# A change to a kernel

A Trainium2 kernel in Tile. Each change is traced through the code before it is run; then its result is given, and at the end why.

## The inputs

From the reference program:

~~~python
D_MODEL = 2048
BATCH = 1
SEQ = 256
DEPTH = 2
CTX_LEN = 256
GRID_W = 64
EPS = 1e-6
SHORT_CONV = 3
A_DK = 128
A_DV = 128
A_HEADS = D_MODEL // 128
A_QK = A_HEADS * A_DK
A_WIDTH = A_HEADS * A_DV
DN_CHUNK = 64
B_WIDTH = D_MODEL
C_WIDTH = D_MODEL
C_GROUPS = D_MODEL // 128
C_CHUNK = 128
D_WIDTH = D_MODEL
D_GROUPS = 4
D_GW = D_WIDTH // D_GROUPS
POOL_RADII = (1, 2, 4, 8)
N_EVEN = (DEPTH + 1) // 2
N_ODD = DEPTH // 2
QKV_W = 2 * A_QK + A_WIDTH
EVEN_SPLITS = (QKV_W, QKV_W + A_WIDTH, QKV_W + A_WIDTH + 4 * A_HEADS,
               QKV_W + A_WIDTH + 4 * A_HEADS + B_WIDTH,
               QKV_W + A_WIDTH + 4 * A_HEADS + 2 * B_WIDTH,
               QKV_W + A_WIDTH + 4 * A_HEADS + 3 * B_WIDTH)
EVEN_COLS = QKV_W + A_WIDTH + 4 * A_HEADS + 4 * B_WIDTH
ODD_SPLITS = (2 * C_WIDTH, 3 * C_WIDTH, 3 * C_WIDTH + D_WIDTH)
ODD_COLS = 3 * C_WIDTH + 2 * D_WIDTH
kernel_name = 'hybrid_deltanet_shortconv_chunkmlp_pool_prefix_dit'
~~~

The reference program's inputs, by name, type and shape:

~~~text
x: float32 [1, 256, 2048]
c: float32 [1, 2048]
ctx: float32 [1, 256, 2048]
c_ctx: float32 [2048]
ada_w: float32 [2, 2048, 6144]
ada_b: float32 [2, 6144]
norm_w: float32 [2, 2048]
e_w_in: float32 [1, 2048, 16448]
e_conv_qkv: float32 [1, 3, 6144]
e_a_log: float32 [1, 2, 16]
e_dt_bias: float32 [1, 2, 16]
e_head_norm: float32 [1, 128]
e_conv_b: float32 [1, 3, 2048]
e_w_out: float32 [1, 4096, 2048]
o_w_in: float32 [1, 2048, 10240]
o_ln_w: float32 [1, 2048]
o_ln_b: float32 [1, 2048]
o_w_s: float32 [1, 16, 128, 128]
o_b_s: float32 [1, 16, 128]
o_pool_w: float32 [1, 4, 512, 512]
o_pool_scale: float32 [1, 2048]
o_w_out: float32 [1, 4096, 2048]
final_norm_w: float32 [2048]
~~~

## The kernel

This version passes the check below. Parts that the changes do not touch are left out, as marked.

~~~python
from contextlib import ExitStack
import numpy as np
import concourse.bass as bass
import concourse.tile as tile
from concourse import mybir
from concourse._compat import with_exitstack
F32 = mybir.dt.float32
BF16 = mybir.dt.bfloat16
F32R = mybir.dt.float32r
I32 = mybir.dt.int32
AF = mybir.ActivationFunctionType
ALU = mybir.AluOpType
PSUM = bass.MemoryType.PSUM
P = 128
D = 2048
KT = 16
NB = (4, 4, 4)
SLOTS = (3, 2)
HEAD = 3
KV = (0, 1, 2)
EPS = 1e-6
NH = 16
ORDER = ((2, 3, 0, 1), (3, 2, 1, 0))
FCUT = (0, 3, 7, 12, 16)
TAIL = (5, 6)
HP = 1
LA = 4
FINK = 2
RATE = (2.5, 0.6, 1.2, 0.4)
LP = (0.0, 0.0, 0.0, 0.0)
CHUNKS = (1, 2, 4, 4, 5)
RADII = (1, 2, 4, 8)
def _blk(w, cols):
    k, n = w.shape
    return np.ascontiguousarray(
        w.reshape(k // P, P, n // cols, cols).transpose(2, 1, 0, 3)
    ).reshape(n // cols, P, (k // P) * cols)
def _col(v):
    return np.ascontiguousarray(v.reshape(-1, P).T)
# ... lines 40 to 108 left out
def body(ctx: ExitStack, tc: tile.TileContext, T, dbg=None):
    nc = tc.nc
    dbg = dbg or {}
    V, S, PE, G = nc.vector, nc.scalar, nc.tensor, nc.gpsimd
    dma = nc.sync.dma_start
    qdma = nc.gpsimd.dma_start
    def pool(name, bufs=1, space=None, stack=ctx, side=None):
        kw = {} if space is None else {"space": space}
        if space is None:
            kw["reuse_waits"] = "tile"
        if side is not None:
            kw["side"] = side
        return stack.enter_context(tc.tile_pool(name=name, bufs=bufs, **kw))
    def tap(name, t):
        if name in dbg:
            dma(dbg[name], t)
# ... lines 125 to 129 left out
    pj = pool("pj", 2, PSUM)
    gp = pool("gp", 4, PSUM)
    cols = const.tile([P, 371], F32, name="cols")
    dma(cols, T["cols"])
    cst = const.tile([P, 578], F32, name="cst")
# ... lines 135 to 140 left out
    hn5 = const.tile([P, 1], F32, name="hn5")
    V.tensor_scalar(hn5, hnorm, 0.5, None, ALU.mult)
    def sigmoid(dst, e, src):
        V.tensor_scalar(dst, src, 0.0, None, ALU.is_ge)
        V.tensor_scalar(e, src, -1.0, None, ALU.mult)
        V.tensor_tensor(e, e, src, ALU.min)
        S.activation(e, e, AF.Exp)
        V.tensor_tensor(dst, dst, e, ALU.max)
        V.tensor_scalar(e, e, 1.0, None, ALU.add)
        V.reciprocal(e, e)
        V.tensor_tensor(dst, dst, e, ALU.mult)
    cs = const.tile([P, KT, 2], F32, name="cs")
    csf = cs.rearrange("p a b -> p (a b)")
    cse = const.tile([P, 2 * KT], F32, name="cse")
# ... lines 155 to 159 left out
    identr = const.tile([P, P], F32R, name="identr")
    mneg = const.tile([P, 2, P], F32R, name="mneg")
    selr = const.tile([P, 64], F32R, name="selr")
# ... lines 163 to 167 left out
    extra = [[], 0]
    tick = [0.0, 0.0, 0, 0.0]
    def wchunk(src, nk, rp=None, hp=None, lp=None, sz=1024, HL=None):
        if extra[0] and hp is None:
            extra[1] += 1
            rp, hp, lp = extra[0][extra[1] % len(extra[0])]
        raw = (rp or wrawp).tile([P, sz], F32, name="raw", tag="raw")
        dma(raw, src)
        H = HL[0] if HL else (hp or whp).tile([P, sz], F32R, name="H", tag="H")
        S.copy(H, raw)
        L = HL[1] if HL else (lp or wlp).tile([P, sz], F32R, name="L", tag="L")
        tick[3] += LP[tick[2]]
        if tick[3] >= 1.0:
            tick[3] -= 1.0
            G.tensor_tensor(L, raw, H, ALU.subtract)
        else:
            V.tensor_tensor(L, raw, H, ALU.subtract)
        tick[1] += tick[0]
        while tick[1] >= 1.0:
            tick[1] -= 1.0
            if tick[2] != 2 or ada_n[0] < 12 * KT + FINK + LA:
                ada_step()
        return [t.rearrange("p (k c) -> p k c", k=nk) for t in (H, L)]
    def proj(src, cols, acts, outs, shared, kts=KT):
        nk = 1024 // cols
        for c in range(kts // nk):
            H, L = wchunk(src[:, c * 1024:(c + 1) * 1024], nk)
            for kk in range(nk):
                k = c * nk + kk
                for n, o in enumerate(outs):
# ... lines 198 to 201 left out
                    for i, (w, t) in enumerate(((wH, 0), (wH, 1), (wL, 0))):
                        for e, a in enumerate(acts):
                            PE.matmul(o[:, e * 256:(e + 1) * 256] if m > 1 else o, w, a[t][:, k, :],
                                      start=st and i == 0 and e == 0, stop=sp and i == 2, skip_group_check=True)
    def projT_n(w, act, n, o, first, last, kks=(0, 1)):
        t = slice(n * P, (n + 1) * P)
        for c, H, L in w:
            for kk in kks:
                xH, xL = act(2 * c + kk)
                st, sp = first and c == w[0][0] and kk == kks[0], last and c == w[-1][0] and kk == kks[-1]
                PE.matmul(o, xH[:, t], H[:, kk, :], start=st, stop=False, skip_group_check=True)
                PE.matmul(o, xH[:, t], L[:, kk, :], start=False, stop=False, skip_group_check=True)
                PE.matmul(o, xL[:, t], H[:, kk, :], start=False, stop=sp, skip_group_check=True)
    def projT(src, act, outs, order, begin=True, end=True, tail=0, slots=()):
        order = list(order)
        groups = [[c] for c in order[:len(order) - tail]] + ([order[len(order) - tail:]] if tail else [])
        for group in groups:
            w = [(c, *wchunk(src[:, c * 1024:(c + 1) * 1024], 2, HL=slots[i] if len(group) > 1 and i < len(slots) else None))
                 for i, c in enumerate(group)]
            ends = (begin and group[0] == order[0], end and group[-1] == order[-1])
            if len(group) == 1:
                for kk in range(2):
                    for n, o in enumerate(outs):
                        projT_n(w, act, n, o, ends[0] and kk == 0, ends[1] and kk == 1, (kk,))
            else:
                for n, o in enumerate(outs):
                    projT_n(w, act, n, o, *ends)
    adap = pool("ada")
    modc = const.tile([P, 64], F32, name="modc")
# ... lines 231 to 233 left out
    def ada_load(u):
        w, col = segs[u // 64][:2]
        k, col = u % KT, col + u // KT % 4 * 512
        araw[u] = adap.tile([P, 512], F32, name="araw", tag="araw", bufs=LA)
        dma(araw[u], w[k * P:(k + 1) * P, col:col + 512])
    def ada_acc(u):
        k, raw = u % KT, araw.pop(u)
        if k == 0:
            aacc[u // KT] = adap.tile([P, 512], F32, name="acc", tag="acc", bufs=2)
            V.tensor_scalar(aacc[u // KT], raw, cs[:, 0, 0:1], None, ALU.mult)
        else:
            V.scalar_tensor_tensor(aacc[u // KT], raw, cs[:, k, 0:1], aacc[u // KT], ALU.mult, ALU.add)
    def ada_fin(s):
        out0, gate = segs[s // 4][2:]
        t = gp.tile([P, 132], F32, name="adc", tag="g")
        for n in range(4):
            PE.matmul(t[32 * n:32 * n + 32, 0:P], ones[:, 0:32], aacc[s][:, n * P:(n + 1) * P], start=True, stop=True)
        ts = adap.tile([P, P], F32, name="ads", tag="ads")
# ... lines 252 to 256 left out
        if gate is not None and s % 4 == 3:
            t = gp.tile([P, P], F32, name="adr", tag="g")
            PE.transpose(t[0:KT], modc[:, out0:out0 + KT], ident)
            r = adap.tile([KT, P], F32, name="arow", tag="ads")
            S.copy(r, t[0:KT])
            dma(rowd[gate].rearrange("(a b) -> a b", a=KT), r)
    ADA_N = 256 + LA + FINK
    def ada_step(n=1):
        for _ in range(max(0, min(n, ADA_N - ada_n[0]))):
            u = ada_n[0]
            if u < 256:
                ada_load(u)
            if LA <= u < 256 + LA:
                ada_acc(u - LA)
            f = u - KT - FINK - LA + 1
            if f >= 0 and f % KT == 0:
                ada_fin(f // KT)
            ada_n[0] += 1
    hx_stack = ExitStack()
    hxp = pool("hx", stack=hx_stack, side="right")
    hxH = hxp.tile([P, KT, 256], F32R, name="hxH")
    hxL = hxp.tile([P, KT, 256], F32R, name="hxL")
    eg, ke, egl, beta, ngc, xb = (const.tile([P, 2, 4, NH], F32, name=n)
                                  for n in ("eg", "ke", "egl", "beta", "ngc", "xb"))
    gHL = const.tile([P, 512], F32R, name="gHL")
    nbr2 = const.tile([P, 2, 4, NH], F32, name="nbr2")
    nzs = const.tile([P, 2, 4, NH], F32, name="nzs")
    ksq = const.tile([P, 4, NH], F32, name="ksq")
    kr2 = const.tile([P, 4, NH], F32, name="kr2")
    yo = const.tile([P, 4, 256], F32, name="yo")
    nrs = const.tile([P, 4, NH], F32, name="nrs")
    conv5 = const.tile([P, 48, 3], F32, name="conv5")
    V.tensor_scalar(conv5, convq.rearrange("p (a b) -> p a b", a=48), 0.5, None, ALU.mult)
    convb_v = convb.rearrange("p (a b) -> p a b", a=16)
    def rsqrt(dst, src):
        n = src.free_size()
        t = rsp.tile([P, 16], F32, name="rst", tag="rst")[:, 0:n]
        y = rsp.tile([P, 16], F32, name="rsy", tag="rsy")[:, 0:n]
        if len(src.shape) == 3:
            t, y = (i.rearrange("p (a b) -> p a b", a=src.shape[1]) for i in (t, y))
        V.tensor_scalar(y.bitcast(I32), src.bitcast(I32), -0.5, float(0x5F3759DF), ALU.mult, ALU.add)
        for i in range(3):
            V.tensor_tensor(t, y, y, ALU.mult)
            V.scalar_tensor_tensor(t, t, -0.5, src, ALU.mult, ALU.mult)
            V.scalar_tensor_tensor(dst if i == 2 else y, t, 1.5, y, ALU.add, ALU.mult)
    def rstd_of(dst, ssq, n):
        V.tensor_scalar(ssq, ssq, 1.0 / n, EPS, ALU.mult, ALU.add)
        rsqrt(dst, ssq)
    def split(dstH, dstL, src):
        S.copy(dstH, src)
        V.tensor_tensor(dstL, src, dstH, ALU.subtract)
    def conv_rows(t, src, w, ctxlen):
        tx = t[:, 0:256].rearrange("p (r w) -> p r w", w=64)
        sx = src[:, 0:256].rearrange("p (r w) -> p r w", w=64)
        V.scalar_tensor_tensor(tx[:, :, 1:], sx[:, :, :-1], w[:, 0:1], tx[:, :, 1:], ALU.mult, ALU.add)
        V.scalar_tensor_tensor(tx[:, :, :-1], sx[:, :, 1:], w[:, 2:3], tx[:, :, :-1], ALU.mult, ALU.add)
        if ctxlen:
            V.scalar_tensor_tensor(t[:, 257:512], src[:, 256:511], w[:, 0:1], t[:, 257:512], ALU.mult, ALU.add)
            V.scalar_tensor_tensor(t[:, 256:511], src[:, 257:512], w[:, 2:3], t[:, 256:511], ALU.mult, ALU.add)
    def conv_silu(cp, dst, src, w, n):
        t = cp.tile([P, n], F32, name="ct", tag="ct")
        S.activation(t, src, AF.Copy, scale=w[:, 1:2])
        conv_rows(t, src, w, n == 512)
        th = cp.tile([P, n], F32, name="cth", tag="cth")
        S.activation(th, t, AF.Tanh)
        V.scalar_tensor_tensor(dst, th, 1.0, t, ALU.add, ALU.mult)
    with ExitStack() as ph1:
        hcp = pool("hc", stack=ph1)
        hcH = hcp.tile([P, KT, 256], F32R, name="hcH")
        hcL = hcp.tile([P, KT, 256], F32R, name="hcL")
        accp = pool("acc", stack=ph1)
        with ExitStack() as ph0:
            tp = pool("tok", stack=ph0)
            tw = pool("tokw", 2, stack=ph0)
            cs32 = tp.tile([P, KT, 32], F32, name="cs32")
# ... lines 332 to 334 left out
            acc = [accp.tile([P, 2, 512], F32, name="kacc", tag=f"kacc{b}") for b in range(6)]
            def ada_cols(j):
                m = gp.tile([P, 264], F32, name="adm", tag="g")
                for c in range(4):
                    raw = wrawp.tile([P, 1024], F32, name="raw", tag="raw")
# ... lines 340 to 343 left out
                ms = tw.tile([P, 256], F32, name="adms", tag="adms")
# ... lines 345 to 350 left out
            mods = tp.tile([P, 2, KT, 2], F32, name="mods")
            b1 = tp.tile([P, KT], F32, name="b1")
            V.tensor_scalar(b1, adab0[:, KT:2 * KT], 1.0, None, ALU.add)
            toks = []
            def load_consts():
                dma(cst, T["consts"][:, 0:578])
                S.copy(identr, ident)
                t = adap.tile([P, 512], F32, name="mn", tag="araw", bufs=LA)[:, 0:256]
                dma(t, T["consts"][:, 578:834])
                S.copy(mneg, t.rearrange("p (a b) -> p a b", a=2))
                S.copy(selr, cst[:, 512:576])
            ssq = tp.tile([P, 4], F32, name="ssq")
            rst = tp.tile([P, 4], F32, name="rst")
            def load_tok(s):
                for n in (2 * s, 2 * s + 1):
                    t = tp.tile([P, D], F32, name=f"tok{n}")
                    dma(t, T[("x", "ctx")[s]][n % 2])
                    toks.append(t)
            def norm_tok(s):
                for n in (2 * s, 2 * s + 1):
                    junk = accp.tile([P, 2, 512], F32, name="junk", tag="kacc5")
                    for e in range(2):
                        S.activation(junk.rearrange("p a b -> p (a b)"), toks[n][:, 1024 * e:1024 * (e + 1)], AF.Square,
                                     accum_out=ssh[:, n, e:e + 1])
                V.reduce_sum(ssq[:, 2 * s:2 * s + 2], ssh[:, 2 * s:2 * s + 2], mybir.AxisListType.X)
                rstd_of(rst[:, 2 * s:2 * s + 2], ssq[:, 2 * s:2 * s + 2], D)
                for q in (slice(0, 512), slice(512, D)):
                    for n in (2 * s, 2 * s + 1):
                        V.tensor_scalar(toks[n][:, q], toks[n][:, q], rst[:, n:n + 1], None, ALU.mult)
            def h_cols(j, srcs=(0, 1)):
                tr = gp.tile([P, 4, P], F32, name="trp", tag="g")
                for s in srcs:
                    aH, aL = ((hxH, hxL), (hcH, hcL))[s]
                    for n in (2 * s, 2 * s + 1):
                        PE.transpose(tr[:, n, :], toks[n][:, j * P:(j + 1) * P], ident)
                    hf = adap.tile([P, 512], F32, name="hf", tag="araw", bufs=LA)[:, 0:256]
                    S.activation(hf, tr[:, 2 * s:2 * s + 2, :].rearrange("p a b -> p (a b)"), AF.Identity,
                                 scale=mods[:, 1, j, s:s + 1], bias=mods[:, 0, j, s:s + 1])
                    split(aH[:, j, :], aL[:, j, :], hf)
            def k_load(e, j):
                return [t[:, 0] for t in wchunk(T["wset"][e, j], 1, rp=k0r, hp=whp, lp=wlp, sz=768)]
            def k_part(w, j, ps, first, last, srcs):
                for n in range(6):
                    wH, wL = (t[:, n * P:(n + 1) * P] for t in w)
                    for i, (w_, t) in enumerate(((wH, 0), (wH, 1), (wL, 0))):
                        for q in srcs:
                            a = ((hxH, hxL), (hcH, hcL))[q]
                            PE.matmul(ps[n][:, q * 256:(q + 1) * 256], w_, a[t][:, j, :],
                                      start=first and i == 0 and q == 0, stop=last and i == 2, skip_group_check=True)
            ssh = tp.tile([P, 4, 2], F32, name="ssh")
# ... lines 401 to 409 left out
            for c, n in enumerate(CHUNKS):
                for e in range(2):
                    pp = [pj.tile([P, 2, 512], F32, name="pj", tag="pj") for _ in range(2)]
                    pg = [gp.tile([P, 512], F32, name="pg", tag="g") for _ in range(2)]
# ... lines 414 to 435 left out
        def row(name):
            return ap.tile([64, 512], F32, name=name)
        def ab_proj():
                nonlocal ab
                wab = ap.tile([P, KT, 64], F32, name="wab")
                dma(wab, T["wab"].rearrange("p (k c) -> p k c", k=KT))
                wHL = ap.tile([P, KT, P], F32R, name="wHL")
                split(wHL[:, :, 0:64], wHL[:, :, 64:128], wab)
                abp = gp.tile([P, 512], F32, name="abps", tag="g")
                for k in range(KT):
                    for t in range(2):
                        for e, a in enumerate(((hxH, hxL), (hcH, hcL))):
                            PE.matmul(abp[:, 256 * e:256 * e + 256], wHL[:, k, :], a[t][:, k, :],
                                      start=k == 0 and t == 0 and e == 0, stop=k == KT - 1 and t == 1,
                                      skip_group_check=True)
                ab, abl = row("ab"), row("a_")
                S.copy(abl, abp[64:128])
                V.tensor_tensor(ab, abp[0:64], abl, ALU.add)
        def ab_rows():
# ... lines 455 to 470 left out
                ea = ap.tile([64, 1], F32, name="ea")
# ... lines 472 to 476 left out
                off = ap.tile([64, 8, 4], F32, name="off")
# ... lines 478 to 492 left out
                gl = ap.tile([64, 4, 2], F32, name="gl")
                glf = gl.rearrange("p c s -> p (c s)")
                V.tensor_copy(glf[D0], c4[D0, :, 3, 15])
                V.tensor_copy(glf[D1], c4[D1, :, 0, 0])
                S.copy(gHL[0:64], gc)
                V.tensor_tensor(gHL[64:128], gc, gHL[0:64], ALU.subtract)
                def v4(t):
                    return t.rearrange("p (c s k) -> p c s k", c=4, s=2)
# ... lines 501 to 506 left out
                V.tensor_copy(kr, w)
                for d, dp in enumerate((D0, D1)):
                    fi, se = d, 1 - d
                    V.tensor_copy(v4(xr)[dp, :, fi, :], v4(w)[dp, :, fi, :])
# ... lines 511 to 519 left out
                for src, dst, o in ((er, eg, 0), (kr, ke, 0), (lr, egl, 0), (br, beta, 16), (ng, ngc, 0), (xr, xb, 0)):
                    t = gp.tile([P, 4, 2, 32], F32, name="rt", tag="g")
                    for n in range(4):
                        PE.transpose(t[:, n].rearrange("p a b -> p (a b)"), src[:, n * P:(n + 1) * P], ident[0:64, 0:64])
                    for d in range(2):
                        V.tensor_copy(dst[:, d], t[:, :, d, o:o + NH])
        cp = pool("cv", 2, stack=ph1)
        ab_proj()
        def finish(b, ps):
            grp, kv, half = b // 4, b // 2 % 2, b % 2
            for n in range(2):
                h = grp * 4 + half * 2 + n
                w = conv5[:, 16 + 16 * kv + h, :]
                ft = cp.tile([P, 512], F32, name="kvT", tag="kvT")
                conv_silu(cp, ft, ps[:, n, :], w, 512)
                tr = gp.tile([P, 4, P], F32, name="kvp", tag="g")
                for m in range(4):
                    PE.transpose(tr[:, m, :], ft[:, m * P:(m + 1) * P], ident)
                tk = cp.tile([P, 4, P], F32, name="kvt", tag="kvt")
                if kv == 0:
                    dma(ktd[h], ft)
                    S.copy(tk, tr)
                    jk = cp.tile([P, P], F32, name="jk", tag="jk")
                    for m in range(4):
# ... lines 544 to 555 left out
        for step, b in enumerate((12, 13, 2, 3, 6, 7, 10, 11, 14, 15)):
            if step == 3:
                tick[0], tick[2] = RATE[0], 0
            ps = pj.tile([P, 2, 512], F32, name="pj", tag="pj")
# ... lines 560 to 563 left out
            if step == 6:
                ab_rows()
        extra[0] = []
    x1d = tc.dram_tile([2, P, D], F32, name="x1d")
    sq4 = const.tile([P, 2, 4], F32, name="sq4")
    rst1 = const.tile([P, 2], F32, name="rst1")
    rsq1 = const.tile([P, 2], F32, name="rsq1")
    def out_proj(wsrc, act, lay, xt, tmpp, pss, parts, tail, post, slots=()):
        for cb in range(4):
            cs_ = slice(cb * 512, (cb + 1) * 512)
            tl = tail if cb == 3 else 0
            if cb < len(pss):
                ps = [pss[cb][:, 0, :], pss[cb][:, 1, :]]
                projT(wsrc[cb], act, ps, parts[1], begin=False, tail=tl)
            else:
                if cb == 3:
                    ps = [gp.tile([P, 512], F32, name="pg", tag="g") for _ in range(2)]
                else:
                    ps = pj.tile([P, 2, 512], F32, name="pj", tag="pj")
                    ps = [ps[:, 0, :], ps[:, 1, :]]
                projT(wsrc[cb], act, ps, parts[0] + parts[1], tail=tl, slots=slots)
            gt = tmpp.tile([P, 512], F32, name="gts", tag="gts")
            dma(gt, rowd[lay:lay + 1, cs_].partition_broadcast(P))
            if cb == 0:
                for n in range(2):
                    dma(xt[n], (T["x"] if lay == 0 else x1d)[n])
            for n in range(2):
                t = tmpp.tile([P, 512], F32, name="opt", tag="opt")
                V.tensor_tensor(t, ps[n], gt, ALU.mult)
                V.tensor_tensor(xt[n][:, cs_], xt[n][:, cs_], t, ALU.add)
                S.activation(t, xt[n][:, cs_], AF.Square, accum_out=sq4[:, n, cb:cb + 1])
                post(cb, n)
    def load_y(H, L, g0, n, ld=dma):
        for c in range(n):
            t = wrawp.tile([P, 4, 256], F32, name="yld", tag="raw")
            ld(t, ydram[4 * (g0 + c):4 * (g0 + c) + 4].rearrange("k p t -> p k t"))
            c4 = slice(4 * (g0 % 4 + c), 4 * (g0 % 4 + c) + 4)
            split(H[:, c4, :], L[:, c4, :], t)
    tick[0], tick[2] = RATE[1], 1
    y_stack = ExitStack()
    with ExitStack() as ph2:
        A2 = pool("ga2", 2, stack=ph2)
        A = pool("ga", stack=ph2)
        I = pool("gi", stack=ph2)
        B = pool("gb", 2, stack=ph2)
        UT = I.tile([P, 2, 16, 64], F32, name="UT")
        V.memset(UT, 0.0)
        for grp in range(4):
            h0 = grp * 4
            hs = slice(h0, h0 + 4)
            KTt = A.tile([P, 4, 512], F32, name="KTt", tag="KTt")
            Kt = A.tile([P, 4, 4, P], F32, name="Kt", tag="Kt")
            Vn = A.tile([P, 4, 4, P], F32, name="Vn", tag="Vn")
            def kv_load(i):
                t, d = ((KTt, ktd), (Kt.rearrange("p h a b -> p h (a b)"), kkd),
                        (Vn.rearrange("p h a b -> p h (a b)"), vvd))[i]
                qdma(t, d[hs].rearrange("h p t -> p h t"))
# ... lines 621 to 623 left out
            QT = A2.tile([P, 4, 256], F32, name="QT", tag="QT")
            rqs = A2.tile([P, 2, 4], F32, name="rqs", tag="rqs")
            ps = pj.tile([P, 4, 256], F32, name="pj", tag="pj")
# ... lines 627 to 632 left out
            qs = [B.tile([P, 2, 256], F32, name="qs", tag="Es") for _ in range(2)]
            for e in range(2):
                S.activation(qs[e], QT[:, 2 * e:2 * e + 2, :], AF.Square)
            rt = gp.tile([P, 264], F32, name="rq", tag="g")
            for n in range(4):
                PE.matmul(rt[32 * n:32 * n + 32, 0:256], ones[:, 0:32], qs[n // 2][:, n % 2, :], start=True, stop=True)
            rs = B.tile([P, 256], F32, name="rs", tag="qs")
            S.copy(rs, rt[:, 0:256])
            rq = rt[:, 256:264].rearrange("p (m n) -> p m n", m=2)
            for m in range(2):
                PE.matmul(rq[:, m, :], rs[:, m * P:(m + 1) * P], sel4, start=True, stop=True)
            qe = A.tile([P, 2, 4], F32, name="qe", tag="qe")
# ... lines 645 to 647 left out
            za = A2.tile([P, 4, 256], F32, name="za", tag="za")
            ps = pj.tile([P, 4, 256], F32, name="pj", tag="pj")
# ... lines 650 to 655 left out
            with (tc.high_priority() if HP else ExitStack()):
# ... lines 657 to 659 left out
                aT = A.tile([P, 2, 2, 4, P], F32, name="aT", tag="aT")
                U = A.tile([P, 2, 4, 4, P], F32, name="U", tag="U")
                for h in range(4):
                    Gm = gp.tile([P, 4, P], F32, name="G", tag="g")
# ... lines 664 to 666 left out
                    Q = gp.tile([P, 2, P], F32, name="Q", tag="g")
# ... lines 668 to 670 left out
                    for d in range(2):
                        hd = h0 + h
                        E = gp.tile([P, 4, P], F32, name="E", tag="g")
                        r0 = 32 * d + hd
                        PE.matmul(E, selr[:, r0:r0 + 1].to_broadcast([P, P]),
                                  gHL.rearrange("p (c k) -> p c k", c=4), start=True, stop=False)
                        PE.matmul(E, identr, mneg[:, d:d + 1, :].to_broadcast([P, 4, P]), start=False, stop=True)
                        Es = B.tile([P, 4, P], F32, name="Es", tag="Es")
                        fi, se = slice(64 * d, 64 * d + 64), slice(64 - 64 * d, 128 - 64 * d)
# ... lines 680 to 688 left out
                Dg = I.tile([P, 32, 32], F32, name="Dg", tag="Dg")
                for d in range(2):
                    for b in range(4):
# ... lines 692 to 694 left out
                        if b % 2:
                            S.copy(dst, src)
                        else:
                            V.tensor_copy(dst, src)
                LB = I.tile([P, 32, 32], F32, name="LB", tag="LB")
                V.transpose(LB[0:64], Dg[0:64])
                V.transpose(LB[64:128].rearrange("p a c -> p c a"), Dg[64:128])
                tmp = I.tile([P, 256], F32, name="ltmp", tag="ltmp")
# ... lines 703 to 709 left out
                DU = I.tile([P, 32, 32], F32, name="DU", tag="Dg")
                DT = I.tile([P, 32, 32], F32, name="DT", tag="DT")
# ... lines 712 to 716 left out
                for d in range(2):
                    for b in range(4):
                        q = 32 * (2 * d + b // 2)
                        ls = slice(16 * (b % 2), 16 * (b % 2) + 16)
                        dst = U[32 * b:32 * b + 32, d, :, :, 32 * b:32 * b + 32].rearrange("p c h i -> p (c h) i")
                        S.copy(dst, DU[q:q + 32, :, ls].rearrange("p s l -> p l s"))
                        if b != 3 * (1 - d):
                            c = 32 * (b % 2)
# ... lines 725 to 729 left out
                PT = gp.tile([P, 16, 32], F32, name="PT", tag="g")
# ... lines 731 to 733 left out
                PTs = I.tile([P, 16, 32], F32, name="PTs", tag="LB")
                S.copy(PTs[:, 0:8, :], PT[:, 0:8, :])
                V.tensor_copy(PTs[:, 8:16, :], PT[:, 8:16, :])
                XT = gp.tile([P, 16, 32], F32, name="XT", tag="g")
# ... lines 738 to 741 left out
                X = gp.tile([P, 16, 32], F32, name="X", tag="g")
# ... lines 743 to 748 left out
                for a, b, c, p, d in quads:
                    if d:
                        S.copy(Uv[a, d, :, b], X[a])
                    else:
                        V.tensor_copy(Uv[a, d, :, b], X[a])
                lo, hi = slice(0, 64), slice(64, 128)
                PTq = I.tile([P, 16, 64], F32, name="PTq", tag="DT")
                for e in range(2):
                    es = slice(8 * e, 8 * e + 8)
                    t = gp.tile([P, 8, 64], F32, name="P6", tag="g")
                    for i in range(8):
                        for d, (a, b) in enumerate(((lo, hi), (hi, lo))):
                            PE.matmul(t[b, i, :], Uv[a, d, 8 * e + i, b], UT[a, d, 8 * e + i, :], start=True, stop=True)
                    if e:
                        V.tensor_copy(PTq[:, es, :], t)
                    else:
                        S.copy(PTq[:, es, :], t)
                for e in range(2):
                    es = slice(8 * e, 8 * e + 8)
                    t = gp.tile([P, 8, 64], F32, name="X6", tag="g")
                    for i in range(8):
                        for d, (a, b) in enumerate(((lo, hi), (hi, lo))):
                            PE.matmul(t[a, i, :], PTq[b, 8 * e + i, :], Uv[b, d, 8 * e + i, b], start=True, stop=True)
                    S.copy(Uv[lo, 0, es, hi], t[lo])
                    V.tensor_copy(Uv[hi, 1, es, lo], t[hi])
                if grp == 0:
                    tap("U", U.rearrange("p d c h i -> p (d c h i)"))
                St = I.tile([P, 2, 4, P], F32, name="St", tag="LB")
                oac2 = I.tile([P, 2, 4, P], F32, name="oacc", tag="DT")
                oacc = [oac2[:, c] for c in range(2)]
                zk2 = I.tile([P, 2, 4, P], F32, name="zk", tag="Dg")
                seen = set()
                for s in range(4):
                    for d in range(2):
                        ch = ORDER[d][s]
                        ct = slice(ch * P, (ch + 1) * P)
                        if s > 0:
                            kS = gp.tile([P, 4, P], F32, name="kS", tag="g")
                            for h in range(4):
                                PE.matmul(kS[:, h, :], KTt[:, h, ct], St[:, d, h, :], start=True, stop=True)
                            r = A.tile([P, 4, P], F32, name="r", tag=f"r{d}")
# ... lines 790 to 792 left out
                            if ch < 2:
                                QS = gp.tile([P, 4, P], F32, name="QS", tag="g")
                                for h in range(4):
                                    PE.matmul(QS[:, h, :], QT[:, h, ct], St[:, d, h, :], start=True, stop=True)
                                for h in range(4):
                                    sc = eg[:, d, ch, h0 + h:h0 + h + 1]
                                    if ch not in seen:
                                        S.activation(oacc[ch][:, h, :], QS[:, h, :], AF.Copy, scale=sc)
                                    else:
# ... lines 802 to 804 left out
                        z = gp.tile([P, 4, P], F32, name="z", tag="g")
# ... lines 806 to 812 left out
                        if ch < 2:
                            zs = A.tile([P, 4, P], F32, name="zs", tag=f"r{d}")
                            S.copy(zs, z)
                        if s < 3:
                            Sp = gp.tile([P, 4, P], F32, name="Sp", tag="g")
                            for h in range(4):
                                PE.matmul(Sp[:, h, :], Kt[:, h, ch, :], zk[:, h, :], start=True, stop=True)
                            if s == 0:
                                S.copy(St[:, d], Sp)
                            else:
                                for h in range(4):
# ... lines 824 to 826 left out
                        if ch < 2:
                            az = gp.tile([P, 4, P], F32, name="az", tag="g")
# ... lines 829 to 833 left out
                ssq = A.tile([P, 2, 4], F32, name="oss", tag="oss")
                fac = A.tile([P, 2, 4], F32, name="fac", tag="fac")
                on = [A.tile([P, 4, P], F32, name="on", tag=f"r{c}") for c in range(2)]
# ... lines 837 to 842 left out
                for c in range(2):
                    V.tensor_tensor(on[c], oacc[c], fac[:, c].unsqueeze(2).to_broadcast([P, 4, P]), ALU.mult)
                    oT = gp.tile([P, 4, P], F32, name="oT", tag="g")
# ... lines 846 to 852 left out
            for j in range(FCUT[grp], FCUT[grp + 1]):
                ps = pj.tile([P, 4, 256], F32, name="pj", tag="pj")
                proj(T["wbb"][j], 512, [(hxH, hxL)], [ps[:, n, :] for n in range(4)], 2)
                cg = B.tile([P, 256], F32, name="cg", tag="ct")
                S.copy(cg, ps[:, 1, :])
                V.tensor_tensor(cg, cg, ps[:, 2, :], ALU.mult)
                t = B.tile([P, 256], F32, name="cbt", tag="cth")
                w = convb_v[:, j, :]
                S.activation(t, cg, AF.Copy, scale=w[:, 1:2])
                conv_rows(t, cg, w, False)
                V.tensor_tensor(t, t, ps[:, 0, :], ALU.mult)
                th = B.tile([P, 256], F32, name="zb", tag="qs")
                S.activation(th, ps[:, 3, :], AF.Tanh, scale=0.5)
                V.scalar_tensor_tensor(th, th, 1.0, ps[:, 3, :], ALU.add, ALU.mult)
                yb = B.tile([P, 256], F32, name="yb", tag="yb")
                V.scalar_tensor_tensor(yb, th, 0.5, t, ALU.mult, ALU.mult)
                dma(ydram[16 + j], yb)
        hx_stack.close()
        ybp = pool("ybp", stack=y_stack, side="right")
        ybH = ybp.tile([P, 16, 256], F32R, name="ybH")
        ybL = ybp.tile([P, 16, 256], F32R, name="ybL")
        def yact(k):
            aH, aL = (yaH, yaL) if k < 16 else (ybH, ybL)
            return aH[:, k % 16, :], aL[:, k % 16, :]
        def out_part(order, begin=False):
            for cb in range(2):
                projT(T["wout0"][cb], yact, [pss[cb][:, 0, :], pss[cb][:, 1, :]], order, begin=begin, end=False)
        pss = [pj.tile([P, 2, 512], F32, name="pj", tag="pj") for _ in range(2)]
        with tc.high_priority():
            load_y(ybH, ybL, 4, 3)
        out_part(range(8, 14), True)
        load_y(ybH, ybL, 7, 1, qdma)
        out_part((14, 15))
    yap = pool("yap", stack=y_stack, side="right")
    yaH = yap.tile([P, 16, 256], F32R, name="yaH")
    yaL = yap.tile([P, 16, 256], F32R, name="yaL")
    load_y(yaH, yaL, 0, 3)
    out_part(range(6))
    split(yaH[:, 12:16, :], yaL[:, 12:16, :], yo)
    yb_part = list(range(8, 16)) + list(range(6))
    tick[0], tick[2] = RATE[2], 2
    def row_rstd(n):
        r = rst1[:, n:n + 1]
        V.reduce_sum(r, sq4[:, n, :], mybir.AxisListType.X)
        V.tensor_scalar(rsq1[:, n:n + 1], r, 1.0 / D, EPS, ALU.mult, ALU.add)
        rsqrt(r, rsq1[:, n:n + 1])
    H1 = pool("h1")
    hH = H1.tile([P, KT, 256], F32R, name="h1H")
    hL = H1.tile([P, KT, 256], F32R, name="h1L")
    Wo = pool("wo", 2)
    A1 = H1.tile([P, KT], F32, name="A1")
    with ExitStack() as ph3:
        x1p = pool("x1p", stack=ph3)
        xw = pool("xw", 2, stack=ph3)
        xh, xl = pool("xh", 2, stack=ph3), pool("xl", 2, stack=ph3)
        x1 = [x1p.tile([P, D], F32, name=f"x1_{n}") for n in range(2)]
        extra[0] = [(None, None, None), (None, xh, xl)]
        def post0(cb, n, now=False):
            if cb < 3 or now:
                dma(x1d[n][:, cb * 512:(cb + 1) * 512], x1[n][:, cb * 512:(cb + 1) * 512])
        slots = [tuple(t[:, 4 * i:4 * i + 4, :].rearrange("p k t -> p (k t)") for t in (hH, hL)) for i in SLOTS]
        out_proj(T["wout0"], yact, 0, x1, Wo, pss, (yb_part, [6, 7]), TAIL[0], post0, slots)
        extra[0] = []
        y_stack.close()
        ada_step(12 * KT + FINK + LA - ada_n[0])
        V.tensor_scalar(A1, mod1[:, KT:2 * KT], 1.0, None, ALU.add)
        V.tensor_tensor(A1, A1, normw[:, KT:2 * KT], ALU.mult)
        def h1_rows(n):
            ts = slice(n * P, (n + 1) * P)
            dg = xw.tile([P, P], F32, name="dg", tag="dg")
            V.tensor_scalar(dg, ident, rst1[:, n:n + 1], None, ALU.mult)
            for g in range(4):
                tr = gp.tile([P, 4, P], F32, name="tr1", tag="g")
                hf = xw.tile([P, 4, P], F32, name="hf1", tag="hf1")
                for i in range(4):
                    PE.matmul(tr[:, i, :], x1[n][:, 512 * g + P * i:512 * g + P * (i + 1)], dg, start=True, stop=True)
                for i in range(4):
                    j = 4 * g + i
                    sc, sh = A1[:, j:j + 1], mod1[:, j:j + 1]
                    if i % 2:
                        V.tensor_scalar(hf[:, i, :], tr[:, i, :], sc, sh, ALU.mult, ALU.add)
                    else:
                        S.activation(hf[:, i, :], tr[:, i, :], AF.Identity, scale=sc, bias=sh)
                split(hH[:, 4 * g:4 * g + 4, ts], hL[:, 4 * g:4 * g + 4, ts], hf)
        def hact(k):
            return hH[:, k, :], hL[:, k, :]
        vps = pj.tile([P, 2, 512], F32, name="pj", tag="pj")
        extra[0] = [(None, None, None), (None, xh, xl)]
        head = [(c, *wchunk(T["wv1"][0][:, c * 1024:(c + 1) * 1024], 2)) for c in range(HEAD)]
        extra[0] = []
        for n in range(2):
            post0(3, n, True)
        for n in range(2):
            row_rstd(n)
            h1_rows(n)
            projT_n(head, hact, n, vps[:, n, :], True, False)
    tick[0], tick[2] = RATE[3], 3
    Wk = pool("wk1", 2)
    C1 = pool("c1")
    Y1 = pool("y1")
    yH = Y1.tile([P, 32, 256], F32R, name="y1H")
    yL = Y1.tile([P, 32, 256], F32R, name="y1L")
    v = [C1.tile([P, D], F32, name=f"v{n}", tag=f"v{n}") for n in range(2)]
    vs = C1.tile([P, 2, 4], F32, name="vs")
    for cb in range(4):
        ps = pj.tile([P, 2, 512], F32, name="pj", tag="pj") if cb else vps
        projT(T["wv1"][cb], hact, [ps[:, 0, :], ps[:, 1, :]], range(0 if cb else HEAD, 8), begin=cb > 0)
        for n in range(2):
            S.activation(v[n][:, cb * 512:(cb + 1) * 512], ps[:, n, :], AF.Gelu_apprx_tanh,
                         accum_out=vs[:, n, cb:cb + 1])
    def silu_to(dst, src, n=256):
        S.activation(dst, src, AF.Tanh, scale=0.5)
        V.scalar_tensor_tensor(dst, dst, 1.0, src, ALU.add, ALU.mult)
    for g in range(4):
        r = RADII[g]
        ps = pj.tile([P, 4, 256], F32, name="pj", tag="pj")
        proj(T["wpz"][2 * g], 512, [(hH, hL)], [ps[:, n, :] for n in range(4)], 2)
        e4 = slice(4 * (g % 2), 4 * (g % 2) + 4)
        dH, dL = yH[:, e4, :], yL[:, e4, :]
        W_ = 64 + 2 * r
        for n in range(4):
            pd = Wk.tile([P, 4, W_], F32, name="pd", tag="pd")
            V.memset(pd, 0.0)
            pv = ps[:, n, :].rearrange("p (r w) -> p r w", w=64)
            S.copy(pd[:, :, r:r + 64], pv)
            cur, width = pd, 1
            while width * 2 <= 2 * r:
                nw = W_ - 2 * width + 1
                nx = Wk.tile([P, 4, W_], F32, name="pn", tag="pn")
                V.tensor_tensor(nx[:, :, 0:nw], cur[:, :, 0:nw], cur[:, :, width:width + nw], ALU.add)
                cur, width = nx, width * 2
            sm = Wk.tile([P, 4, 64], F32, name="sm", tag="sm")
# ... lines 985 to 988 left out
        ps = pj.tile([P, 4, 256], F32, name="pj", tag="pj")
# ... lines 990 to 992 left out
        ps = pj.tile([P, 4, 256], F32, name="pj", tag="pj")
        proj(T["poolw"][g], 512, [(dH, dL)], [ps[:, n, :] for n in range(4)], 2, kts=4)
        ps5 = Wk.tile([P, 4], F32, name="ps5", tag="ps5")
        V.tensor_scalar(ps5, pscale[:, 4 * g:4 * g + 4], 0.5, None, ALU.mult)
        for n in range(4):
            V.scalar_tensor_tensor(zs[:, n, :], ps[:, n, :], ps5[:, n:n + 1], zs[:, n, :], ALU.mult, ALU.mult)
        split(yH[:, 16 + 4 * g:20 + 4 * g, :], yL[:, 16 + 4 * g:20 + 4 * g, :], zs)
    nmu = C1.tile([P, 2], F32, name="nmu")
    V.reduce_sum(nmu, vs, mybir.AxisListType.X)
    V.tensor_scalar(nmu, nmu, -1.0 / D, None, ALU.mult)
    vv = C1.tile([P, 2], F32, name="vv")
    vr = C1.tile([P, 2], F32, name="vr")
    vs2 = C1.tile([P, 2, 4], F32, name="vs2")
    for n in range(2):
        for e in range(4):
            es = slice(e * 512, (e + 1) * 512)
            jk = Wo.tile([P, 512], F32, name="vjk", tag="opt")
# ... lines 1010 to 1012 left out
    for e in range(4):
        es = slice(e * 512, (e + 1) * 512)
        lnw = Wk.tile([P, 512], F32, name="lnw", tag="lnw", bufs=1)
        qdma(lnw, T["lnw"][:, es].partition_broadcast(P))
        lnb = Wk.tile([P, 512], F32, name="lnb", tag="lnb", bufs=1)
# ... lines 1018 to 1023 left out
    for blk in range(8):
        ps = pj.tile([P, 4, 256], F32, name="pj", tag="pj")
        proj(T["wuz"][blk], 512, [(hH, hL)], [ps[:, n, :] for n in range(4)], 2)
        wsT = Wk.tile([P, 2, P], F32, name="wsT", tag="wsT")
        qdma(wsT.rearrange("p g q -> p (g q)"), T["wsT"][:, blk * 256:(blk + 1) * 256])
        bsb = Wk.tile([P, 2, P], F32, name="bsb", tag="bsb")
        qdma(bsb.rearrange("p g q -> p (g q)"), T["bs"][:, blk * 256:(blk + 1) * 256].partition_broadcast(P))
        for n in range(2):
            gi = 2 * blk + n
            sp = gp.tile([P, 2, P], F32, name="sp", tag="g")
            for c in range(2):
                PE.matmul(sp[:, c, :], v[c][:, gi * P:(gi + 1) * P], wsT[:, n, :], start=True, stop=True)
            st = Wk.tile([P, 2, P], F32, name="st", tag="st")
            V.tensor_tensor(st, sp, bsb[:, n:n + 1, :].to_broadcast([P, 2, P]), ALU.add)
            st = st.rearrange("p a b -> p (a b)")
            ug = Wk.tile([P, 256], F32, name="ug", tag="ug")
            S.activation(ug, ps[:, n, :], AF.Gelu_apprx_tanh)
            zg = Wk.tile([P, 256], F32, name="zg", tag="zg")
            silu_to(zg, ps[:, 2 + n, :])
            V.tensor_tensor(ug, ug, st, ALU.mult)
            V.scalar_tensor_tensor(ug, zg, 0.5, ug, ALU.mult, ALU.mult)
            split(yH[:, gi, :], yL[:, gi, :], ug)
    x2 = [C1.tile([P, D], F32, name=f"x2_{n}", tag=f"v{n}") for n in range(2)]
    fws = []
    for e in range(4):
        if e < 2:
            fw = Wk.tile([P, 512], F32, name="fw", tag=("lnw", "lnb")[e], bufs=1)
# ... lines 1051 to 1054 left out
    def post1(cb, n):
        if cb < 3:
            es = slice(cb * 512, (cb + 1) * 512)
            G.tensor_tensor(x2[n][:, es], x2[n][:, es], fws[cb], ALU.mult)
            return
        row_rstd(n)
        r = rst1[:, n:n + 1]
        for e in (3, 0, 1, 2):
            xe = x2[n][:, e * 512:(e + 1) * 512]
            if e == 3:
                V.scalar_tensor_tensor(xe, xe, r, fws[3], ALU.mult, ALU.mult)
            elif e == 1:
                V.tensor_scalar(xe, xe, r, None, ALU.mult)
            else:
                S.activation(xe, xe, AF.Copy, scale=r)
            dma(T["out"][n][:, e * 512:(e + 1) * 512], xe)
    slots = [tuple(t.rearrange("p k t -> p (k t)")[:, 1024 * i:1024 * (i + 1)] for t in (hH, hL)) for i in range(4)]
    out_proj(T["wout1"], lambda k: (yH[:, k, :], yL[:, k, :]), 1, x2, Wo, [], (list(range(8, 16)), list(range(8))),
             TAIL[1], post1, slots)
def build(arrays, dbg_shapes=None):
    import concourse.bacc as bacc
    nc = bacc.Bacc("TRN2", target_bir_lowering=False, num_devices=1, dynamic_dma_scratch_size=4096)
    T = {}
    for name, a in arrays.items():
        T[name] = nc.dram_tensor(f"in_{name}", a.shape, mybir.dt.from_np(a.dtype), kind="ExternalInput").ap()
    T["out"] = nc.dram_tensor("out_0", (2, P, D), F32, kind="ExternalOutput").ap()
    dbg = {}
    for name, s in (dbg_shapes or {}).items():
        dbg[name] = nc.dram_tensor(f"dbg_{name}", s, F32, kind="ExternalOutput").ap()
    with tile.TileContext(nc, schedule_with_timeline_sim=True) as tc:
        body(tc, T, dbg)
    return nc
def kernel(**inputs):
    from concourse.bass_utils import run_bass_kernel_spmd
    arrays = layout(inputs)
    nc = build(arrays)
    r = run_bass_kernel_spmd(nc, [{f"in_{k}": v for k, v in arrays.items()}], core_ids=[0])
    return r.results[0]["out_0"].reshape(1, 256, D)
~~~

## The check

Each version is built for the chip and then run in the instruction-level simulator with its race detector on. The run must end, and the outputs must be finite and agree with the reference within bounds. A version can fail by a data race, a semaphore race, a deadlock, NaN or inf, wrong values, a read of memory that it has not written, or a refusal by the build. The simulator fills memory that was never written with NaN and refuses most reads of bytes that still belong to an earlier tile. Tile gives a tile its slot at its first write; tiles of one tag take their slots in the order in which the code first writes them, while other ready work may be reordered; a deadlock over slots is found when the kernel is built.

## Change 1, to the kernel above

~~~diff
--- before.py
+++ after.py
@@ -568,31 +568,35 @@
     sq4 = const.tile([P, 2, 4], F32, name="sq4")
     rst1 = const.tile([P, 2], F32, name="rst1")
     rsq1 = const.tile([P, 2], F32, name="rsq1")
-    def out_proj(wsrc, act, lay, xt, tmpp, pss, parts, tail, post, slots=()):
-        for cb in range(4):
+    def out_proj(wsrc, act, lay, xt, tmpp, pss, parts, tail, post, slots=(), cbs=(0, 1, 2, 3), part=None):
+        for pos, cb in enumerate(cbs):
             cs_ = slice(cb * 512, (cb + 1) * 512)
-            tl = tail if cb == 3 else 0
-            if cb < len(pss):
-                ps = [pss[cb][:, 0, :], pss[cb][:, 1, :]]
+            tl = tail if pos == 3 else 0
+            if pos < len(pss):
+                ps = [pss[pos][:, 0, :], pss[pos][:, 1, :]]
                 projT(wsrc[cb], act, ps, parts[1], begin=False, tail=tl)
             else:
-                if cb == 3:
+                if pos == 3:
                     ps = [gp.tile([P, 512], F32, name="pg", tag="g") for _ in range(2)]
                 else:
                     ps = pj.tile([P, 2, 512], F32, name="pj", tag="pj")
                     ps = [ps[:, 0, :], ps[:, 1, :]]
-                projT(wsrc[cb], act, ps, parts[0] + parts[1], tail=tl, slots=slots)
+                projT(wsrc[cb], act, ps, parts[0], tail=tl, slots=slots)
             gt = tmpp.tile([P, 512], F32, name="gts", tag="gts")
             dma(gt, rowd[lay:lay + 1, cs_].partition_broadcast(P))
-            if cb == 0:
+            if pos == 0:
                 for n in range(2):
                     dma(xt[n], (T["x"] if lay == 0 else x1d)[n])
             for n in range(2):
+                if part is not None and pos >= len(pss):
+                    pt = part[:, pos - len(pss), n]
+                    V.tensor_tensor(pt, pt, gt, ALU.mult)
+                    V.tensor_tensor(xt[n][:, cs_], xt[n][:, cs_], pt, ALU.add)
                 t = tmpp.tile([P, 512], F32, name="opt", tag="opt")
                 V.tensor_tensor(t, ps[n], gt, ALU.mult)
                 V.tensor_tensor(xt[n][:, cs_], xt[n][:, cs_], t, ALU.add)
                 S.activation(t, xt[n][:, cs_], AF.Square, accum_out=sq4[:, n, cb:cb + 1])
-                post(cb, n)
+                post(pos, cb, n)
     def load_y(H, L, g0, n, ld=dma):
         for c in range(n):
             t = wrawp.tile([P, 4, 256], F32, name="yld", tag="raw")
@@ -874,22 +878,27 @@
         def yact(k):
             aH, aL = (yaH, yaL) if k < 16 else (ybH, ybL)
             return aH[:, k % 16, :], aL[:, k % 16, :]
-        def out_part(order, begin=False):
-            for cb in range(2):
-                projT(T["wout0"][cb], yact, [pss[cb][:, 0, :], pss[cb][:, 1, :]], order, begin=begin, end=False)
+        partp = pool("part", stack=y_stack, side="right")
+        part = partp.tile([P, 2, 2, 512], F32, name="part")
+        def out_part(cbs, pss, order, begin=False, end=False):
+            for cb, ps in zip(cbs, pss):
+                projT(T["wout0"][cb], yact, [ps[:, 0, :], ps[:, 1, :]], order, begin=begin, end=end)
         pss = [pj.tile([P, 2, 512], F32, name="pj", tag="pj") for _ in range(2)]
         with tc.high_priority():
             load_y(ybH, ybL, 4, 3)
-        out_part(range(8, 14), True)
+        out_part((0, 1), pss, range(8, 14), True)
         load_y(ybH, ybL, 7, 1, qdma)
-        out_part((14, 15))
+        out_part((0, 1), pss, (14, 15), end=True)
+        for i in range(2):
+            S.copy(part[:, i], pss[i])
+        pss = [pj.tile([P, 2, 512], F32, name="pj", tag="pj") for _ in range(2)]
+        out_part((2, 3), pss, range(8, 16), True)
     yap = pool("yap", stack=y_stack, side="right")
     yaH = yap.tile([P, 16, 256], F32R, name="yaH")
     yaL = yap.tile([P, 16, 256], F32R, name="yaL")
     load_y(yaH, yaL, 0, 3)
-    out_part(range(6))
+    out_part((2, 3), pss, range(6))
     split(yaH[:, 12:16, :], yaL[:, 12:16, :], yo)
-    yb_part = list(range(8, 16)) + list(range(6))
     tick[0], tick[2] = RATE[2], 2
     def row_rstd(n):
         r = rst1[:, n:n + 1]
@@ -904,14 +913,14 @@
     with ExitStack() as ph3:
         x1p = pool("x1p", stack=ph3)
         xw = pool("xw", 2, stack=ph3)
-        xh, xl = pool("xh", 2, stack=ph3), pool("xl", 2, stack=ph3)
+        xh, xl = pool("xh", 1, stack=ph3), pool("xl", 1, stack=ph3)
         x1 = [x1p.tile([P, D], F32, name=f"x1_{n}") for n in range(2)]
-        extra[0] = [(None, None, None), (None, xh, xl)]
-        def post0(cb, n, now=False):
-            if cb < 3 or now:
+        extra[0] = [(None, None, None), (None, None, None), (None, xh, xl)]
+        def post0(pos, cb, n, now=False):
+            if pos < 3 or now:
                 dma(x1d[n][:, cb * 512:(cb + 1) * 512], x1[n][:, cb * 512:(cb + 1) * 512])
         slots = [tuple(t[:, 4 * i:4 * i + 4, :].rearrange("p k t -> p (k t)") for t in (hH, hL)) for i in SLOTS]
-        out_proj(T["wout0"], yact, 0, x1, Wo, pss, (yb_part, [6, 7]), TAIL[0], post0, slots)
+        out_proj(T["wout0"], yact, 0, x1, Wo, pss, (list(range(8)), [6, 7]), TAIL[0], post0, slots, (2, 3, 0, 1), part)
         extra[0] = []
         y_stack.close()
         ada_step(12 * KT + FINK + LA - ada_n[0])
@@ -937,11 +946,11 @@
         def hact(k):
             return hH[:, k, :], hL[:, k, :]
         vps = pj.tile([P, 2, 512], F32, name="pj", tag="pj")
-        extra[0] = [(None, None, None), (None, xh, xl)]
+        extra[0] = [(None, None, None), (None, None, None), (None, xh, xl)]
         head = [(c, *wchunk(T["wv1"][0][:, c * 1024:(c + 1) * 1024], 2)) for c in range(HEAD)]
         extra[0] = []
         for n in range(2):
-            post0(3, n, True)
+            post0(3, 1, n, True)
         for n in range(2):
             row_rstd(n)
             h1_rows(n)
@@ -1052,7 +1061,7 @@
             fw = yo.rearrange("p a b -> p (a b)")[:, (e - 2) * 512:(e - 1) * 512]
         qdma(fw, T["fnw"][:, e * 512:(e + 1) * 512].partition_broadcast(P))
         fws.append(fw)
-    def post1(cb, n):
+    def post1(pos, cb, n):
         if cb < 3:
             es = slice(cb * 512, (cb + 1) * 512)
             G.tensor_tensor(x2[n][:, es], x2[n][:, es], fws[cb], ALU.mult)
@@ -1069,7 +1078,7 @@
                 S.activation(xe, xe, AF.Copy, scale=r)
             dma(T["out"][n][:, e * 512:(e + 1) * 512], xe)
     slots = [tuple(t.rearrange("p k t -> p (k t)")[:, 1024 * i:1024 * (i + 1)] for t in (hH, hL)) for i in range(4)]
-    out_proj(T["wout1"], lambda k: (yH[:, k, :], yL[:, k, :]), 1, x2, Wo, [], (list(range(8, 16)), list(range(8))),
+    out_proj(T["wout1"], lambda k: (yH[:, k, :], yL[:, k, :]), 1, x2, Wo, [], (list(range(8, 16)) + list(range(8)), []),
              TAIL[1], post1, slots)
 def build(arrays, dbg_shapes=None):
     import concourse.bacc as bacc
~~~

### Trace

1. Hunks in order.
- `out_proj`: gains `cbs` and `part`. Position `pos` replaces `cb` for `pss`, the tail, the gp tiles and the `xt` load. Full blocks use only `parts[0]`, and a `part` term is added for `pos >= len(pss)`.
- Phase 2 end: new right-side pool `part`, tile [P,2,2,512] F32. The first `pss` pair (columns 0,1) closes after chunks 8..15 and is copied out. A second pair (columns 2,3) takes 8..15.
- After phase 2: `range(6)` goes to columns 2,3, and `yb_part` is removed.
- `ph3`: `xh`, `xl` drop to one buffer, the `extra` cycle becomes three entries, and the call uses `(2, 3, 0, 1)`.
- `post0(3, 1, n, True)`, the `post1` signature, and the `parts` of the layer 1 call.

2. Is every contraction chunk summed exactly once per column block? `projT_n` reads `act(2 * c + kk)`, so c=8 gives k=16 (`ybH`), c=15 gives k=30,31, and c=0..7 gives k=0..15 (`yaH`).
- Columns 0,1: 8..13, then 14,15 into the first pair, copied to `part`; later `list(range(8))` into fresh PSUM. Total 16.
- Columns 2,3: `range(8, 16)`, `range(6)`, then `parts[1]` = [6,7]. Total 16.
- Layer 1: `parts[0]` is 8..15 then 0..7, with `pss` empty. Total 16.

3. Start flags. The first call has begin=True: start is set for c=8, kk=0, i.e. once per n, and each `ps[:, n, :]` is 512 fp32, one whole bank. The call on (14, 15) has begin=False, so it accumulates, and `end=True` sets stop on c=15, kk=1. The second pair starts again at c=8 with begin=True. Positions 2 and 3 use the default begin=True on chunk 0. In position 3 the tail group is [3..7] with `group[0] != order[0]`, so no second start clears the bits. The PSUM page of the Trainium skill says a start clears the bank's written bits; with one group per bank nothing foreign is cleared.

4. Does `part` line up in index? `S.copy(part[:, i], pss[i])` has [P,2,512] on both sides, PSUM read by ScalarE into fp32 SBUF, which is legal. i is column block 0 or 1. At pos 2, `cbs[2]` is 0 and `part[:, 0, n]` is read; at pos 3, block 1 and `part[:, 1, n]`. All 2×2×512 elements are written before. The gate multiplies both portions: `pt*gt` and `ps*gt`. Each `pt` is scaled once, as each (pos, n) is visited once.

5. Is `zip(cbs, pss)` consistent with `out_proj`? pss[0] accumulates block 2, and at pos 0 cb=2 with `pss[0]`. At pos 1 it is block 3 with pss[1]. The rebinding of `pss` is passed explicitly to `out_part`, so no closure takes the wrong pair.

6. PSUM slots. `pj` has two slots of two banks each. The second pair is first written after the first pair, whose last readers are the two copies; those copies depend only on yb matmuls. Could the second pair hold slots that the delta-net group needs? Its `pj` uses (`QT`, `za`, `wbb`) all precede in code, and the later work takes `gp`. Position 2 takes a slot after pos 0's `V.tensor_tensor(t, ps[n], gt...)`. Position 3 takes two of four `gp` slots; two remain. No cycle.

7. Weight slots in the tail, with fewer `xh`. Position 3 has tail 5: chunks [3,4,5,6,7] live together. The first two use `slots`; the remaining three advance `extra[1]` consecutively modulo 3, so exactly one takes `xh/xl` and two take `whp/wlp`. The declaration of `whp` is left out. Layer 1 holds six chunks with four `slots` and an empty `extra`, so at least two slots exist there in the passing code. `head` also holds three: again one `xh` and two `whp`. Its `xh` slot waits for the tail matmuls, which need nothing from the head. It closes.

8. The slots in `hH`, `hL` (`SLOTS` 3,2) are written only in the tail group, as `len(group) > 1` guards them; `h1_rows` rewrites them only after `rst1`, which needs `sq4` from the tail's sums. Tile tracks both.

9. Gate and modulation timing. `rowd[0]` must be written earlier in code than the first `gts` load. Chunks before that load rise from 28+2 to 44+2, so the ada counter is further along, never behind. In phase 2 chunks fall from 36 to 20, but `ada_step(12 * KT + FINK + LA - ada_n[0])` fills up to 198 before `mod1` is read. Phase 3 then needs at most 64 steps to 262. Its chunks are 29 + 4·18 + 8·8 = 165, times 0.4 = 66, plus 16 more chunks before layer 1's first gate load. Enough.

10. Space, first `ph3`. Added: 2·2·512·4 = 8192. Removed: two 4096 buffers. Net zero; outer pools unchanged.

11. Space, end of phase 2, where nothing was removed. Printed tiles: A2 16448; A 24576+8192+16384+4096+96 = 53344; I 8192+4096+4096+1024+4096 = 21504; B 12288. Sum 103584. Right side 32768+8192 = 40960. Total 144544. Is that above another peak? `ph3` holds H1 32832, Wo 8192, x1p 16384, xw 5120, xh/xl 8192 = 70720, right 73728, total 144448: 96 bytes less. The last phase holds H1 32832, Wo 8192, Y1 65536, v 16384, small C1 tiles 160, and Wk 2·8736+4096 = 21568: 144672. That already fits, so 144544 fits by printed lines. Left-out tiles in phase 2 cannot be counted.

12. Pool nesting: right side holds ybp, part, yap in that order on `y_stack`, closed in reverse. The last `part` read is in `out_proj`, before `y_stack.close()`.

13. Order of `x1`. The `dma(xt[n], ...)` runs at pos 0 before any addition, full width. `post0` stores blocks 2, 3, 0 for pos 0..2, then `post0(3, 1, n, True)` stores block 1. All four blocks of `x1d` are written. `sq4` columns are indexed by cb, so all four are filled before `row_rstd`. `post1` keeps `cb < 3` with the natural order, so `fws[cb]` is right.

14. New operands: `V.tensor_tensor(pt, pt, gt, ALU.mult)` is all SBUF fp32, in place with identical patterns. The add into `xt` likewise. Rounding changes are of fp32 size only.

15. Weighing. No fault followed from any step. The riskiest new access is the reuse of the two `pj` slots for the second pair while `part` must carry the first; it is closed by `S.copy(part[:, i], pss[i])`, the first pair's last reader, ahead of the second pair's first write. The remaining doubt is the 8 KiB growth within phase 2. The forecast is that the version passes.

Verdict before the run: it passes the check (chance of passing: 88 in 100).

### Result

The version passed the check. It also gave the right result on a Trainium2 chip.

## Why change 1 passed

A near version deadlocked:

~~~text
DeadlockException: Deadlock detected!
Tile H_17065 (needed by I-17066, InstTensorCopy from kernel.py::177) is waiting for a slot of tag 'H' (without tag= or offset=, a tile's tag is its name) of pool 'xh' (bufs=1); all of that tag's slots are held by H_17053.
Tile H_17312 (needed by I-17313, InstTensorCopy from kernel.py::177) is waiting for a slot of tag 'H' (without tag= or offset=, a tile's tag is its name) of pool 'wh' (bufs=4); all of that tag's slots are held by H_17059, H_17255, H_17273, H_17291.
[cut]
~~~

From that version to this one:

~~~diff
--- before.py
+++ after.py
@@ -916,5 +916,5 @@
         xh, xl = pool("xh", 1, stack=ph3), pool("xl", 1, stack=ph3)
         x1 = [x1p.tile([P, D], F32, name=f"x1_{n}") for n in range(2)]
-        extra[0] = [(None, None, None), (None, xh, xl)]
+        extra[0] = [(None, None, None), (None, None, None), (None, xh, xl)]
         def post0(pos, cb, n, now=False):
             if pos < 3 or now:
@@ -947,5 +947,5 @@
             return hH[:, k, :], hL[:, k, :]
         vps = pj.tile([P, 2, 512], F32, name="pj", tag="pj")
-        extra[0] = [(None, None, None), (None, xh, xl)]
+        extra[0] = [(None, None, None), (None, None, None), (None, xh, xl)]
         head = [(c, *wchunk(T["wv1"][0][:, c * 1024:(c + 1) * 1024], 2)) for c in range(HEAD)]
         extra[0] = []
~~~

The tightest place is the weight slots once `xh` and `xl` have one buffer. `head` keeps HEAD=3 split chunks live until both `projT_n(head, ...)` calls have run. While `extra[0]` is set, `wchunk` advances `extra[1]` on each call that passes no `hp`, also when `HL` supplies the tiles. With three entries, any three consecutive calls without `HL` give exactly one `xh` tile and two `wh` tiles, so `extra[0] = [(None, None, None), (None, None, None), (None, xh, xl)]` keeps demand within one buffer. The tail is alike: chunks 3 to 7 are live together, two in `slots`, three drawn from the cycle.

The near version differed only in the two `extra[0]` lists. With two entries, three calls can go `xh`, `wh`, `xh`. The message shows this: `H_17065` waits on `xh`, held by `H_17053`, while `H_17059` sits in `wh`. If this is `head`, the first `xh` tile is last read by the `projT_n(head, ...)` call for n = 1, which the code places after the matmuls on the third chunk for n = 0.

This is likely `head`: the later `wh` holders 17255, 17273 and 17291 are 18 apart, which suits single chunks with 12 matmuls each. Those chunks fill `wh` behind the blocked head. The kernel before the change used the two-entry cycle too, but `pool("xh", 2, stack=ph3)` gave room for two. The rule comes from code and message. The passing version also gave the right result on the chip; the near one gave no program.

The trace in hindsight. Step 7 decided it: it counted three cycle-drawn chunks in the tail and three in `head`, one of them in `xh`. Step 15 ranked the `pj` reuse as riskiest, although the near version broke at the `xh` slot of step 7. The totals of steps 9, 10 and 11 recount the same (20 against 36 chunks, 165 chunks, 144544 and 144448 bytes). Step 7 rested on the left-out declaration of `whp`, which the message shows with bufs=4. Step 9 rested on one left-out pool projection and step 11 on left-out tiles. The result settles the space doubt of step 11 and the slot order of step 6.

To carry over. When a change cuts a pool's buffers and alters a cycle that spreads tiles over pools, count how many tiles each run of chunks kept live together can draw from that pool, for every starting value of the counter.
